# A change to a kernel

A Trainium2 kernel in raw Bass. Each change is traced through the code before it is run; then its result is given, and at the end why.

## The inputs

From the reference program:

~~~python
D_MODEL = 1024
BATCH = 1
SEQ = 128
DEPTH = 2
DEC_BATCH = 1
DEC_SEQ = 512
PAST_LEN = 256
GRID_W = 64
MLA_HEADS = D_MODEL // 128
MLA_NOPE = 64
MLA_ROPE = 32
MLA_V = 64
MLA_Q_RANK = 384
MLA_KV_RANK = 256
ROPE_BASE = 10000.0
Q_BLOCK = 128
HG_HEADS = D_MODEL // 256
HG_DK = 64
HG_DV = 64
HG_CHUNK = 16
HG_Z_CLIP = 60.0
MASK_NEG = -1e30
RW_HEADS = D_MODEL // 256
RW_HD = 64
RW_W_RANK = 64
RW_A_RANK = 64
RW_G_RANK = 128
RW_GN_EPS = 64e-5
N_EXPERTS = 16
EXPERT_FF = 1024
EC_FACTOR = 2
MLA_WIDTH = MLA_HEADS * MLA_V
HG_KW = HG_HEADS * HG_DK
HG_WIDTH = HG_HEADS * HG_DV
RW_WIDTH = RW_HEADS * RW_HD
MIX_WIDTH = MLA_WIDTH + HG_WIDTH + RW_WIDTH
MLA_COLS = MLA_Q_RANK + MLA_KV_RANK + MLA_ROPE
HG_COLS = 3 * HG_KW + 2 * HG_WIDTH
RW_COLS = 3 * RW_WIDTH + 2 * RW_W_RANK + 2 * RW_A_RANK + RW_G_RANK
IN_COLS = MLA_COLS + HG_COLS + RW_COLS
DEEPNORM_ALPHA = (2 * DEPTH) ** 0.25
DEEPNORM_BETA = (8 * DEPTH) ** -0.25
LN_EPS = 1e-5
RMS_EPS = 1e-6
~~~

The reference program's inputs, by name, type and shape:

~~~text
x_prompt: float32 [1, 128, 1024]
x_sample: float32 [1, 512, 1024]
cache_ckv: float32 [1, 2, 256, 256]
cache_krope: float32 [1, 2, 256, 32]
state_hgrn: float32 [1, 2, 2, 4, 64, 64]
state_rwkv: float32 [1, 2, 2, 4, 64, 64]
c: float32 [1, 1024]
c_ctx: float32 [1024]
ada_w: float32 [2, 1024, 6144]
ada_b: float32 [2, 6144]
w_in: float32 [2, 1024, 3104]
mla_q_norm: float32 [2, 384]
mla_w_uq: float32 [2, 384, 768]
mla_kv_norm: float32 [2, 256]
mla_w_ukv: float32 [2, 256, 1024]
hg_lb_logits: float32 [2, 2, 256]
hg_norm: float32 [2, 256]
rw_mu: float32 [2, 2, 1152]
rw_w0: float32 [2, 2, 256]
rw_w2: float32 [2, 2, 64, 256]
rw_a0: float32 [2, 2, 256]
rw_a2: float32 [2, 2, 64, 256]
rw_g2: float32 [2, 128, 256]
rw_k_k: float32 [2, 256]
rw_k_a: float32 [2, 256]
rw_r_k: float32 [2, 256]
rw_gn_w: float32 [2, 256]
rw_gn_b: float32 [2, 256]
w_out: float32 [2, 1024, 1024]
ln_g: float32 [2, 2, 1024]
ln_b: float32 [2, 2, 1024]
router: float32 [2, 1024, 16]
ex_w1: float32 [2, 16, 1024, 1024]
ex_w3: float32 [2, 16, 1024, 1024]
ex_w2: float32 [2, 16, 1024, 1024]
~~~

## The kernel

This version passes the check below. Parts that the changes do not touch are left out, as marked.

~~~python
from contextlib import ExitStack
import numpy as np
import concourse.bass as bass
from concourse import mybir
F32 = mybir.dt.float32
U32 = mybir.dt.uint32
ALU = mybir.AluOpType
ACT = mybir.ActivationFunctionType
AX = mybir.AxisListType.X
P = 128
DEPTH, DM, NPR, NSM = 2, 1024, 128, 512
NTOK = NPR + NSM
TILES = NTOK // P
KD = DM // P
PAST = 256
GRID_W = 64
NH, NOPE, ROPE, DV = 8, 64, 32, 64
QK = NOPE + ROPE
QR, KVR = 384, 256
MLA_COLS = QR + KVR + ROPE
HH, HD = 4, 64
HG0 = MLA_COLS
RW0 = HG0 + 5 * HH * HD
NRW = 9
# ... lines 25 to 27 left out
WIDE = 96
ORDER = (((0, CAPS, 0, 1), (CAPS, CAP, CAPS, 0)), ((0, CAPS, WIDE - CAPS, 1), (CAPS, CAP, 0, 0)))
C = 64
NCH = NTOK // C
ARENA = 40600
LV = 7
# ... lines 34 to 40 stand in the diff
    return n + 1 + (n >= NPR)
def constants():
# ... lines 43 to 46 left out
    for j in range(LV):
        h = 1 << j
        same = s // (2 * h) == t // (2 * h)
# ... lines 50 to 55 stand in the diff
        strict, incl = ((a < b), (a <= b)) if d == 0 else ((a > b), (a >= b))
        for r in range(2):
            rwm[r * C:(r + 1) * C, d, :C] = strict
            rwm[r * C:(r + 1) * C, d, C:] = incl
    bds = m[:, 1:7].sum(1).transpose(2, 0, 1)
    blk = (s // C == t // C).astype(np.float32)
# ... lines 62 to 77 left out
    reset[:, 0, 0::C] = 0
    reset[:, 1, C - 1::C] = 0
# ... lines 80 to 92 stand in the diff
def layout(i):
    f = lambda n: np.asarray(i[n])
# ... lines 95 to 102 stand in the diff
        "cvec": np.stack([f("c_ctx").reshape(KD, P), f("c").reshape(KD, P)], -1).transpose(1, 0, 2),
        "ada_w": f("ada_w"), "ada_b": f("ada_b"),
# ... lines 105 to 107 left out
        "w_uv": ukv[..., 1, :].reshape(DEPTH, 2, P, NH * DV).transpose(0, 2, 1, 3),
        "c_ckv": f("cache_ckv").reshape(DEPTH, PAST, KVR), "c_kr": f("cache_krope").reshape(DEPTH, PAST, ROPE),
# ... lines 110 to 117 stand in the diff
        "s_rw": f("state_rwkv").reshape(DEPTH, 2, HH, HD, HD).transpose(0, 1, 2, 4, 3).reshape(DEPTH, 2, 2, P, HD),
        "w_out": f("w_out"), "ln_g": f("ln_g"), "ln_b": f("ln_b"),
# ... lines 120 to 128 left out
class Chain:
    def __init__(self, eng, sem, at=0):
        self.eng, self.sem, self.n = eng, sem, at
    def add(self, ins):
        self.n += 1
        ins.then_inc(self.sem, 1)
        return self.n
    def join(self):
        self.eng.wait_ge(self.sem, self.n)
    def link(self, ins):
        self.add(ins)
        self.join()
def program(nc, d, o, taps=(), depth=DEPTH, stop=99):
    ctx = ExitStack()
    used = []
    with ctx:
        def sb(name, shape, dt=F32):
            return ctx.enter_context(nc.sbuf_tensor(name, shape, dt))
# ... lines 147 to 151 left out
        ident = sb("ident_sb", [P, P])
        hgm = sb("hgm_sb", [P, 2, (LV + 1) * P])
        rwm = sb("rwm_sb", [P, 2, P])
        bds = sb("bds_sb", [P, 2, P])
        blk = sb("blk_sb", [P, P])
# ... lines 157 to 160 left out
        lball = sb("lball", [P, DEPTH, 4])
        lb = sb("lb_sb", [P, 4])
# ... lines 163 to 169 stand in the diff
        mod_d = nc.dram_tensor("mod_d", (2, 6, KD, P), F32, kind="Internal").ap()
        h2_d = nc.dram_tensor("h2_d", (NTOK, DM), F32, kind="Internal").ap()
        def part(at, *shape, rows=P, dt=F32):
            n = int(np.prod(shape))
            v = arena[0:rows, at:at + n]
            if dt != F32:
                v = v.bitcast(dt)
            if len(shape) > 1:
                names = "abcdef"[:len(shape)]
                v = v.rearrange(f"p ({' '.join(names)}) -> p {' '.join(names)}", **dict(zip(names, shape)))
            return v, at + n
        hT, a0 = part(0, KD, NTOK)
# ... lines 182 to 188 stand in the diff
            c = Chain(eng, chains[kind], count[kind])
            return c
        def done(kind, c):
            count[kind] = c.n
        S = {n: sem(n) for n in ("ld_const", "tap", "st_y")}
        S.update({n: ctx.enter_context(nc.semaphore(n)) for n in ("ld_x0", "ld_x1") + EXPERT_WEIGHT_SEMS})
        with nc.Block() as block:
# ... lines 196 to 199 left out
            def _(sp):
                for dst, src in ((ident, "ident"), (blk, "blk"), (rot, "rot")):
                    sp.dma_start(dst[:, :], d[src]).then_inc(S["ld_const"], 16)
                sp.dma_start(hgm[:, :, :].rearrange("p a b -> p (a b)"), d["hgm"]).then_inc(S["ld_const"], 16)
                sp.dma_start(rwm[:, :, :].rearrange("p a b -> p (a b)"), d["rwm"]).then_inc(S["ld_const"], 16)
                sp.dma_start(bds[:, :, :].rearrange("p a b -> p (a b)"), d["bds"]).then_inc(S["ld_const"], 16)
# ... lines 206 to 208 left out
                sp.dma_start(lg.rearrange("p a b -> p (a b)"), d["lb"]).then_inc(S["ld_const"], 16)
# ... lines 210 to 250 left out
        e = Shared()
        e.nc, e.d, e.o, e.x, e.ident, e.hgm = nc, d, o, x, ident, hgm
# ... lines 253 to 259 stand in the diff
        with nc.Fori(0, depth) as l:
            e.l = l
            last = []
# ... lines 263 to 294 left out
def phase_modulation(e):
    nc, d, l, S = e.nc, e.d, e.l, e.S
# ... lines 297 to 302 left out
    ps = e.ps
    with nc.Block() as block:
        @block.sync
        def _(sp):
            e.clear_last(sp)
            sp.dma_start(brow, d["ada_b"][l].rearrange("(o n) -> o n", o=1).to_broadcast([2, 6 * DM])).then_inc(S["ld_adab"], 16)
            for n in range(NB):
                if n >= RING:
                    sp.wait_ge(S["ada_ps"], n - RING + 1)
                sp.dma_start(slot[:, n % RING], d["ada_w"][l].rearrange("(k p) n -> p k n", p=P)[:, :, n * 512:(n + 1) * 512]
# ... lines 313 to 319 stand in the diff
            sp.dma_start(mt, e.mod_d.rearrange("g s k p -> (g s k) p")).then_inc(S["mod_in"], 16)
            sp.wait_ge(S["ld_par"], 32)
        @block.tensor
        def _(pe):
# ... lines 324 to 333 left out
            nc.tensor.transpose(ps[:, 0, 0:96], mt, e.ident[0:96, 0:96]).then_inc(S["modt"], 1)
# ... lines 335 to 352 left out
def phase_project(e):
# ... lines 354 to 360 stand in the diff
    groups += [("T", c, g) for c in range(NT) for g in (1, 0)]
    groups += [("tok", t, s) for t in range(TILES) for s in range(3)]
    with nc.Block() as block:
# ... lines 364 to 373 left out
        def _(pe):
            for n, (kind, a, b) in enumerate(groups):
# ... lines 376 to 380 left out
                if kind == "x":
                    for k in range(4):
                        kk = 4 * b + k
# ... lines 384 to 397 left out
        def place(n):
# ... lines 399 to 405 stand in the diff
            return dst, ps[:, n % 8, 0:c1 - c0]
        @block.scalar
        def _(act):
            for n in range(0, len(groups), 2):
                act.wait_ge(S["pj_ps"], n + 1)
                kind, a, b = groups[n]
                if kind == "x":
                    g = 1 if a else 0
                    for k in range(4):
                        kk = 4 * b + k
                        i = nc.scalar.activation(e.hT[:, kk, a * P:(a + 1) * P], ps[:, n % 8, k * P:(k + 1) * P], ACT.Identity,
                                                 bias=e.modc[:, g, 0, kk:kk + 1], scale=e.modc[:, g, 1, kk:kk + 1])
                else:
                    dst, src = place(n)
# ... lines 420 to 445 left out
def phase_attention(e):
    nc, d, o, l, S, ps, tok = e.nc, e.d, e.o, e.l, e.S, e.ps, e.tok
# ... lines 448 to 466 left out
    units = [(h, t) for h in range(NH) for t in range(TILES)]
    U = len(units)
# ... lines 469 to 472 left out
    with nc.Block() as block:
# ... lines 474 to 543 left out
            def scores(i):
                h, t = units[i]
                if t == 0:
                    pe.wait_ge(S["qk_free"], 5 * (h + 1))
                    pe.wait_ge(S["k_rope"], 1)
                if i >= 2:
                    pe.wait_ge(S["sc_exp"], i - 1)
                elif i == 0:
                    pe.wait_ge(S["v_ev"], KT)
                c0, c1 = keys(t)
                m = nc.tensor.matmul(ps[:, 2 * (i % 2), 0:min(512, c1 - c0)], QT[:, h % 2, t * P:(t + 1) * P],
                                     Kh[:, h % 2, c0:min(c0 + 512, c1)], start=True, stop=True)
                if c1 - c0 > 512:
                    m = nc.tensor.matmul(ps[:, 2 * (i % 2) + 1, 0:c1 - c0 - 512], QT[:, h % 2, t * P:(t + 1) * P],
                                         Kh[:, h % 2, c0 + 512:c1], start=True, stop=True)
                m.then_inc(S["sc_ps"], 1)
# ... lines 560 to 654 left out
        def _(dve):
# ... lines 656 to 675 left out
            def rotate(h):
# ... lines 677 to 683 left out
                nc.vector.tensor_tensor(QT[NOPE:QK, b, NPR:NTOK], QT[NOPE:QK, b, NPR:NTOK], r1, ALU.add).then_inc(S["qk_free"], 1)
# ... lines 685 to 700 left out
            for i, (h, t) in enumerate(units):
# ... lines 702 to 711 left out
                src = ps[:, 4:6, :].rearrange("p a b -> p (a b)")
                nc.vector.tensor_copy(pT[:, i % 2, 0:c1 - c0], src[:, 0:c1 - c0]).then_inc(S["pt_sb"], 1)
# ... lines 714 to 781 stand in the diff
                             Sfin[:, dr]).then_inc(S["st_state"], 16)
            sp.wait_ge(S["st_state"], 32)
# ... lines 784 to 823 stand in the diff
                pool.wait_ge(S["lv1"], k)
# ... lines 825 to 994 stand in the diff
    "rw_kmax", "rw_krt", "rw_kn", "rw_kd", "rw_bon", "rw_E", "rw_ex", "rw_pre", "rw_G0", "rw_G", "m_ps", "l_ps",
# ... lines 996 to 999 left out
def phase_rwkv(e):
    nc, d, o, l, S, ps = e.nc, e.d, e.o, e.l, e.S, e.ps
    R = slice(0, NTOK)
    HI, LO = slice(C, P), slice(0, C)
    kk, z = e.part(e.a0, 2, NTOK)
# ... lines 1005 to 1018 left out
    Sfin, z = e.part(z, 4, 2, HD)
    yst0 = z
    Yst, z = e.part(z, 2, TILES, HH, P)
    sq, _ = e.part(yst0, NCH * HH * HD, rows=C)
# ... lines 1023 to 1030 left out
    ys, _ = e.part(e.a2, NCH, HH * HD, rows=C)
    mid, z = e.part(z, 4, NCH)
    end, z = e.part(z, 4, NCH)
# ... lines 1034 to 1037 left out
    rs, z = e.part(z, NCH * HH, rows=C)
# ... lines 1039 to 1057 left out
    with nc.Block() as block:
# ... lines 1059 to 1147 left out
                c.link(nc.gpsimd.tensor_scalar(by_chunk(T[:, 1, R]), KB[:, dp, :, 1, :], -1.0, col("ka", p), ALU.add, ALU.mult))
# ... lines 1149 to 1158 left out
                nc.gpsimd.tensor_scalar(F[:, 6 + p, R], F[:, 6 + p, R], col("rk", p), None, ALU.mult).then_inc(S["rw_bon"], 1)
# ... lines 1160 to 1329 left out
        def _(dve):
# ... lines 1331 to 1338 left out
                    v.add(nc.vector.scalar_tensor_tensor(F[:, c, c0:c1], e.rwT[:, c, q0:q0 + c1 - c0], col("mu0", c), F[:, c, c0:c1],
                                                         ALU.mult, ALU.add))
# ... lines 1341 to 1344 left out
                    v.add(nc.vector.scalar_tensor_tensor(F[:, c, c0:c1], e.rwT[:, c, q0:q0 + c1 - c0], col("mu1", c), F[:, c, c0:c1],
                                                         ALU.mult, ALU.add))
# ... lines 1347 to 1350 left out
                nc.vector.tensor_scalar(kk[:, p, R], F[:, 2 + p, R], col("kk", p), None, ALU.mult).then_inc(S["rw_k0"], 1)
# ... lines 1352 to 1439 left out
            for s, chunks in enumerate(steps):
# ... lines 1441 to 1453 left out
                if s == 1:
                    v.link(nc.vector.tensor_copy(Sm, S0b))
                    dve.sem_inc(S["rw_sfin"], 1)
                dve.sem_inc(S["sm"], 1)
                for dr in range(2):
                    dst = ys[:, chunks[dr], :]
                    src = ps[LO, 5, dr * 4 * HD:(dr + 1) * 4 * HD]
# ... lines 1461 to 1465 left out
                dve.sem_inc(S["y_ev"], 1)
            yv = ys.rearrange("p c (h v) -> p (c h) v", v=HD)
            col3 = lambda a: a.rearrange("p (n o) -> p n o", o=1).to_broadcast([C, NCH * HH, HD])
            row3 = lambda i: e.prow[LO, i:i + 1, :].to_broadcast([C, NCH, HH * HD])
# ... lines 1470 to 1472 left out
            dve.sem_inc(S["gn_c"], 1)
            dve.wait_ge(S["gn_sq"], 1)
            v.link(nc.vector.reduce_sum(rs, sq.rearrange("p (n v) -> p n v", v=HD), AX))
            dve.sem_inc(S["gn_var"], 1)
# ... lines 1477 to 1484 stand in the diff
            v.link(nc.vector.tensor_tensor(Vv, Vv, col3(mu), ALU.mult))
# ... lines 1486 to 1489 left out
            dve.sem_inc(S["rw_out"], 1)
            e.done("dve", v)
def norm_steps(e, pre, src, brow, gb, y, st, src_ready, src_sem):
    nc, S, x = e.nc, e.S, e.x
    def vector(dve, v):
        dve.wait_ge(S[pre + "ld"], 32)
        for t in range(TILES):
# ... lines 1497 to 1505 left out
            if src_sem:
                dve.sem_inc(S[src_sem], 1)
# ... lines 1508 to 1512 left out
            dve.sem_inc(S[pre + "var"], 1)
# ... lines 1514 to 1516 left out
            dve.sem_inc(S[pre + "nm"], 1)
    def scalar(act):
        for t in range(TILES):
            act.wait_ge(S[pre + "var"], t + 1)
            nc.scalar.activation(st[:, t, 14:15], st[:, t, 13:14], ACT.Sqrt, bias=e.eps[:, 1:2]).then_inc(S[pre + "sd"], 1)
# ... lines 1522 to 1544 left out
    nc, d, l, S, ps = e.nc, e.d, e.l, e.S, e.ps
# ... lines 1546 to 1635 left out
    nc, d, l, S, ps = e.nc, e.d, e.l, e.S, e.ps
    mem = expert_memory(e)
    iu, iota, iP, gP, iC, gC = (mem[k] for k in ("iu", "iota", "iP", "gP", "iC", "gC"))
    hT, z = e.part(0, KD, NTOK)
# ... lines 1640 to 1648 left out
    NG = 2 * TILES
# ... lines 1650 to 1746 left out
    nc, d, l, S, ps = e.nc, e.d, e.l, e.S, e.ps
# ... lines 1748 to 1751 left out
    hT = (hA, hB[:, :, P - WIDE:])
# ... lines 1753 to 1880 left out
            def add(i):
                for k, (t, h) in enumerate(blocks):
                    dve.wait_ge(S["sp_ps"], i * 10 + (k + 1))
                    nc.vector.tensor_tensor(yacc[:, t, h * 512:(h + 1) * 512], yacc[:, t, h * 512:(h + 1) * 512], ps[:, 6 + h, :],
                                            ALU.add).then_inc(S["sc_ev"], 1)
# ... lines 1886 to 1909 left out
    nc, S = e.nc, e.S
# ... lines 1911 to 1955 left out
~~~

## The check

Each version is built for the chip and then run in the instruction-level simulator with its race detector on. The run must end, and the outputs must be finite and agree with the reference within bounds. A version can fail by a data race, a semaphore race, a deadlock, NaN or inf, wrong values, a read of memory that it has not written, or a refusal by the build. The simulator fills memory that was never written with NaN and refuses most reads of bytes that still belong to an earlier tile. The race detector takes semaphore waits and drains, with what follows from them, as order. Queue order serves between TensorE's matmuls and transposes, except in the row-tile case below; on another engine it does not order a compute instruction's write after an earlier compute instruction's read, whatever the distance. It also counts as data races, when nothing orders them, two engines on one PSUM bank and 32-partition quadrant, reads included; two matmuls from different row tiles of one tiling mode into one bank and quadrant; and two Pool instructions in which different Q7 cores both read or both write the same 16 partitions, the cores being counted from each operand's start partition. A wait on an engine's compute instruction covers its earlier compute instructions. Most reads of SBUF or PSUM bytes last written under another tensor's name are refused, padding included.

## Change 1, to the kernel above

~~~diff
--- before.py
+++ after.py
@@ -34,7 +34,7 @@
 ALPHA = float((2 * DEPTH) ** 0.25)
 SCALE = float(QK) ** -0.5
 PAD = NTOK + 3
-TOKC = MLA_COLS + 2 * HH * HD
+TOKC = MLA_COLS + HH * HD
 HGT = 6
 WRING = 6
 def pad_at(n):
@@ -50,6 +50,8 @@
         m[0, j + 1] = same & (s % (2 * h) < h) & (t % (2 * h) >= h)
         m[1, j + 1] = m[0, j + 1].T
     hgm = m.transpose(2, 0, 1, 3).reshape(P, 2 * (LV + 1) * P)
+    far = [[i[(i % (2 << j) >= 1 << j) != (d == 1)] for j in range(LV)] for d in range(2)]
+    hgf = np.stack([np.concatenate([m[d, 0]] + [m[d, j + 1][:, far[d][j]] for j in range(LV)], 1) for d in range(2)], 1)
     rwm = np.zeros((P, 2, P), np.float32)
     a, b = np.arange(C)[:, None], np.arange(C)[None, :]
     for d in range(2):
@@ -80,13 +82,14 @@
     iota = np.broadcast_to(np.arange(NTOK, dtype=np.float32), (P, NTOK))
     base = np.broadcast_to(np.where(np.arange(CAP) < CAPS, NPR, 0).astype(np.float32), (NE, CAP))
     return {
-        "ident": np.eye(P, dtype=np.float32), "hgm": hgm, "rwm": rwm.reshape(P, -1), "bds": bds.reshape(P, -1),
+        "ident": np.eye(P, dtype=np.float32), "hgm": hgm, "hgf": hgf, "rwm": rwm.reshape(P, -1), "bds": bds.reshape(P, -1),
         "blk": blk, "rope": rope.reshape(QK, -1), "rot": rot, "reset": reset.reshape(P, -1), "iota": iota,
         "base": base,
     }
 PC = {}
 _n = 0
-for _name, _w in (("qn", 3), ("mu0", 9), ("mu1", 9), ("w0", 4), ("a0", 4), ("kk", 2), ("ka", 2), ("rk", 2)):
+for _name, _w in (("qn", 3), ("mu0", 9), ("mu1", 9), ("w0", 4), ("a0", 4), ("kk", 2), ("ka", 2), ("rk", 2),
+                   ("hn", 2)):
     PC[_name] = _n
     _n += _w
 NPC = _n
@@ -95,8 +98,9 @@
     cols = lambda a: a.reshape(DEPTH, -1, P).transpose(0, 2, 1)
     w = f("w_in").reshape(DEPTH, KD, P, -1)
     tch = [HG0 + P * n for n in (0, 1)] + [HG0 + 2 * HH * HD + P * n for n in range(4)] + [RW0 + P * n for n in range(NRW)]
+    tch += [HG0 + 4 * HH * HD + P * n for n in (0, 1)]
     w_t = np.stack([w[:, :, :, c:c + P] for c in tch], 1).transpose(0, 1, 3, 2, 4)
-    tok = np.concatenate([w[..., :MLA_COLS], w[..., HG0 + 256:HG0 + 512], w[..., HG0 + 1024:HG0 + 1280]], -1)
+    tok = np.concatenate([w[..., :MLA_COLS], w[..., HG0 + 256:HG0 + 512]], -1)
     ukv = f("mla_w_ukv").reshape(DEPTH, 2, P, NH, 2, NOPE)
     out = {
         "x": np.concatenate([f("x_prompt").reshape(NPR, DM), f("x_sample").reshape(NSM, DM)], 0),
@@ -110,8 +114,8 @@
         "lb": f("hg_lb_logits").reshape(DEPTH * 4, P).T,
         "pcol": np.concatenate([cols(f(n)) for n in
                                 ("mla_q_norm",)] + [cols(f("rw_mu")[:, 0]), cols(f("rw_mu")[:, 1])] +
-                               [cols(f(n)) for n in ("rw_w0", "rw_a0", "rw_k_k", "rw_k_a", "rw_r_k")], -1),
-        "prow": np.concatenate([f(n) for n in ("mla_kv_norm", "hg_norm", "rw_gn_w", "rw_gn_b")], -1),
+                               [cols(f(n)) for n in ("rw_w0", "rw_a0", "rw_k_k", "rw_k_a", "rw_r_k", "hg_norm")], -1),
+        "prow": np.concatenate([f(n) for n in ("mla_kv_norm", "rw_gn_w", "rw_gn_b")], -1),
         "w_wa": np.stack([f("rw_w2"), f("rw_a2")], 1).reshape(DEPTH, 2, P, HH * HD).transpose(0, 2, 1, 3),
         "w_g2": f("rw_g2"),
         "s_hg": f("state_hgrn").reshape(DEPTH, 2, 2, P, HD),
@@ -163,7 +167,7 @@
         oml = sb("oml", [P, 4])
         modc = sb("modc", [P, 2, 6, KD])
         pcol = sb("pcol_sb", [P, NPC])
-        prow = sb("prow_sb", [P, 4, 256])
+        prow = sb("prow_sb", [P, 3, 256])
         eps = sb("eps_sb", [P, 3])
         arena = sb("arena", [P, ARENA])
         ps = ctx.enter_context(nc.psum_tensor("ps", [P, 8, 512], F32))
@@ -182,7 +186,8 @@
         mixT = hT
         hgT, a1 = part(a0, HGT, NTOK)
         rwT, a2 = part(a1, NRW, PAD)
-        tok, FREE = part(a2, TILES, TOKC)
+        tok, z = part(a2, TILES, TOKC)
+        gT, FREE = part(z, 2, NTOK)
         chains = {k: sem(k + "_chain") for k in ("dve", "act", "pool", "pe")}
         count = dict.fromkeys(chains, 0)
         def chain(kind, eng):
@@ -253,7 +258,7 @@
         e.rwm, e.bds, e.blk, e.rope, e.rot, e.reset = rwm, bds, blk, rope, rot, reset
         e.scT, e.lball, e.lb, e.oml, e.modc, e.pcol = scT, lball, lb, oml, modc, pcol
         e.prow, e.eps, e.ps, e.mod_d, e.h2_d, e.part = prow, eps, ps, mod_d, h2_d, part
-        e.hT, e.mixT, e.hgT, e.rwT, e.tok, e.a0 = hT, mixT, hgT, rwT, tok, a0
+        e.hT, e.mixT, e.hgT, e.rwT, e.tok, e.gT, e.a0 = hT, mixT, hgT, rwT, tok, gT, a0
         e.a1, e.a2, e.FREE, e.chains, e.count, e.chain = a1, a2, FREE, chains, count, chain
         e.done = done
         clear_all()
@@ -313,7 +318,7 @@
                              ).then_inc(S[f"ld_ada{n % RING}"], 16)
             sp.dma_start(e.pcol[:, :], d["pcol"][l]).then_inc(S["ld_par"], 16)
             sp.dma_start(e.prow[:, :, :].rearrange("p a b -> p (a b)"),
-                         d["prow"][l].rearrange("(o n) -> o n", o=1).to_broadcast([P, 1024])).then_inc(S["ld_par"], 16)
+                         d["prow"][l].rearrange("(o n) -> o n", o=1).to_broadcast([P, 3 * 256])).then_inc(S["ld_par"], 16)
             sp.wait_ge(S["ada_row"], NB)
             sp.dma_start(e.mod_d.rearrange("g s k p -> g (s k p)"), mrow).then_inc(S["mod_out"], 16)
             sp.wait_ge(S["mod_out"], 16)
@@ -354,7 +359,7 @@
     nc, d, l, S, ps = e.nc, e.d, e.l, e.S, e.ps
     tokw, z = e.part(e.FREE, KD, TOKC)
     ring, z = e.part(z, WRING, KD, P)
-    NT = HGT + NRW
+    NT = HGT + NRW + 2
     spans = ((0, 512), (512, MLA_COLS), (MLA_COLS, TOKC))
     groups = [("x", t, h) for t in range(TILES) for h in range(2)]
     NX = len(groups)
@@ -399,7 +404,12 @@
             kind, a, b = groups[n]
             if kind == "T":
                 c0, c1 = (NPR, NTOK) if b else (0, NPR)
-                dst = e.hgT[:, a, c0:c1] if a < HGT else e.rwT[:, a - HGT, pad_at(c0):pad_at(c0) + c1 - c0]
+                if a < HGT:
+                    dst = e.hgT[:, a, c0:c1]
+                elif a < HGT + NRW:
+                    dst = e.rwT[:, a - HGT, pad_at(c0):pad_at(c0) + c1 - c0]
+                else:
+                    dst = e.gT[:, a - HGT - NRW, c0:c1]
             else:
                 c0, c1 = spans[b]
                 dst = e.tok[:, a, c0:c1]
@@ -714,68 +724,90 @@
             output(U - 1)
             e.done("dve", v)
 HGRN_SEMS = (
-    "st_state", "ld_hg", "hg_q", "hg_z", "hg_e", "hg_prep", "lv0", "lv1", "at_ps", "at_sb", "oh_ps", "ou_sb",
-    "kr_ps", "kr_sb", "kv_ps", "st_new", "hg_state", "hg_o", "hg_sq", "hg_ss", "hg_rt", "hg_on", "ho_ps", "ho_ev",
+    "st_state", "ld_hg", "hg_mask", "hg_zero", "hg_q", "hg_z", "hg_e", "hg_prep", "hg_kl0", "lv0", "lv1", "at_ps", "at_sb",
+    "oh_ps", "ou_sb", "kr_ps", "kr_sb", "kv_ps", "st_new", "hg_state", "hg_g", "hg_o", "hg_sq", "hg_ss", "hg_rt", "hg_on",
 )
 def phase_hgrn(e):
     nc, d, o, l, S, ps, tok = e.nc, e.d, e.o, e.l, e.S, e.ps, e.tok
+    HP = P // 2
     q = e.hgT[:, 0:2, :]
     f = e.hgT[:, 2:6, :]
-    vcol, gcol = MLA_COLS, MLA_COLS + HH * HD
+    qz = e.mixT[:, 4:8, :].rearrange("p (a b) n -> p a b n", a=2)
+    oT = tok[:, :, 0:2 * P].rearrange("p t (a n) -> p t a n", a=2)
+    vcol = MLA_COLS
     kT, z = e.part(e.FREE, 4, NTOK)
-    QL, KL, Pb, Rb, KRt, Sst = [], [], [], [], [], []
+    QL, QF, KL, KR, Pb, Rb, KRt, Sst = [], [], [], [], [], [], [], []
     for _ in range(2):
-        v, z = e.part(z, LV + 1, 2, P); QL.append(v)
-        v, z = e.part(z, LV, 2, P); KL.append(v)
+        v, z = e.part(z, LV, 2, 2, HP); QL.append(v)
+        v, z = e.part(z, 2, P); QF.append(v)
+        v, z = e.part(z, LV - 1, 2, P); KL.append(v)
+        v, z = e.part(z, 2, P); KR.append(v)
         v, z = e.part(z, 2, P); Pb.append(v)
         v, z = e.part(z, 2, P); Rb.append(v)
         v, z = e.part(z, 2, P); KRt.append(v)
-        v, z = e.part(z, 2, 2, HD); Sst.append(v)
+        v, z = e.part(z, 2, 2, 2, HD); Sst.append(v)
     Sfin, z = e.part(z, 2, 2, HD)
     Ft, z = e.part(z, 2 * TILES, 2)
-    am, z = e.part(z, 2, (LV + 1) * P)
-    oS, z = e.part(z, TILES, HH * HD)
-    ssq, z = e.part(z, TILES * HH)
+    am, z = e.part(z, 2, 4 * (LV + 2) * HP)
+    hgf, z = e.part(z, 2, (LV + 2) * HP)
     assert z <= ARENA, z
+    sq = kT[:, 0:2, :].rearrange("p a n -> p (a n)").rearrange("p (t a n) -> p t a n", t=TILES, a=2)
+    rs = kT[:, 2:4, :]
+    og = am[:, 0, 0:2 * NTOK].rearrange("p (a n) -> p a n", a=2)
     units = [(0, 0), (0, 1), (1, 0), (4, 1), (2, 0), (3, 1), (3, 0), (2, 1), (4, 0), (1, 1)]
     U = len(units)
     last = ((4, 0), (1, 1))
-    def levels(eng, c, u):
+    NG = 5
+    parts = ((0, P), (P, NTOK))
+    def halves(a, h, s):
+        return a.rearrange("p a (n s h) -> p a n s h", s=2, h=h)[:, :, :, s, :]
+    def levels(eng, c, u, tile_free):
         t, dr = units[u]
         cols = slice(t * P, (t + 1) * P)
-        Pd, Rd = Pb[dr], Rb[dr]
+        Pd, Rd, k = Pb[dr], Rb[dr], kT[:, 2 * dr:2 * dr + 2, cols]
         c.add(eng.tensor_copy(Pd, f[:, 2 * dr:2 * dr + 2, cols]))
         c.link(eng.memset(Rd, 1.0))
+        yield
         near, far = (0, 1) if dr == 0 else (1, 0)
-        yield
-        for j in range(LV + 1):
+        for j in range(LV):
             h = 1 << j
-            i = c.add(eng.tensor_tensor(QL[dr][:, j], q[:, :, cols], Pd, ALU.mult))
-            yield
+            n = P // (2 * h)
+            for a in range(2):
+                c.add(eng.tensor_tensor(
+                    QL[dr][:, j, a].rearrange("p b (n h) -> p b n h", h=h),
+                    qz[:, a, :, cols].rearrange("p b (n s h) -> p b n s h", s=2, h=h)[:, :, :, far, :],
+                    halves(Pd, h, far)[:, a:a + 1].to_broadcast([P, 2, n, h]), ALU.mult))
+                yield
             if j:
-                c.add(eng.tensor_tensor(KL[dr][:, j - 1], kT[:, 2 * dr:2 * dr + 2, cols], Rd, ALU.mult))
+                c.add(eng.tensor_tensor(halves(KL[dr][:, j - 1], h, near), halves(k, h, near), halves(Rd, h, near), ALU.mult))
                 yield
             c.join()
-            if j == LV:
-                end = P - 1 if dr == 0 else 0
-                c.link(eng.tensor_copy(Ft[:, u, :], Pd[:, :, end:end + 1].rearrange("p a b -> p (a b)")))
-                break
-            Pv = Pd.rearrange("p a (n s h) -> p a n s h", s=2, h=h)
-            Rv = Rd.rearrange("p a (n s h) -> p a n s h", s=2, h=h)
-            n = P // (2 * h)
             edge = h - 1 if dr == 0 else 0
-            c.link(eng.tensor_tensor(Rv[:, :, :, near, :], Rv[:, :, :, near, :],
-                                     Pv[:, :, :, far, edge:edge + 1].to_broadcast([P, 2, n, h]), ALU.mult))
+            c.link(eng.tensor_tensor(halves(Rd, h, near), halves(Rd, h, near),
+                                     halves(Pd, h, far)[:, :, :, edge:edge + 1].to_broadcast([P, 2, n, h]), ALU.mult))
             yield
-            c.link(eng.tensor_tensor(Pv[:, :, :, far, :], Pv[:, :, :, far, :],
-                                     Pv[:, :, :, near, edge:edge + 1].to_broadcast([P, 2, n, h]), ALU.mult))
+            c.link(eng.tensor_tensor(halves(Pd, h, far), halves(Pd, h, far),
+                                     halves(Pd, h, near)[:, :, :, edge:edge + 1].to_broadcast([P, 2, n, h]), ALU.mult))
             yield
+        tile_free()
+        end = P - 1 if dr == 0 else 0
+        c.add(eng.tensor_copy(Ft[:, u, :], Pd[:, :, end:end + 1].rearrange("p a b -> p (a b)")))
+        c.add(eng.tensor_tensor(KR[dr], k, Rd, ALU.mult))
+        yield
+        c.link(eng.tensor_tensor(QF[dr], q[:, :, cols], Pd, ALU.mult))
+    def bank(g):
+        w = 512 if g < 4 else 256
+        return ps[:, g, 0:w], slice(512 * g, 512 * g + w)
     with nc.Block() as block:
         @block.sync
         def _(sp):
             e.clear_last(sp)
+            sp.dma_start(hgf, d["hgf"]).then_inc(S["hg_mask"], 16)
+            sp.wait_ge(S["hg_zero"], 1)
             for dr in range(2):
-                sp.dma_start(Sst[dr][:, 1], d["s_hg"][l, dr].rearrange("a p v -> p a v")).then_inc(S["ld_hg"], 16)
+                for b in range(2):
+                    sp.dma_start(Sst[dr][b * HD:(b + 1) * HD, 1, :, b, :],
+                                 d["s_hg"][l, dr, :, b * HD:(b + 1) * HD, :].rearrange("a p v -> p a v")).then_inc(S["ld_hg"], 16)
             sp.wait_ge(S["hg_state"], 2)
             for dr in range(2):
                 sp.dma_start(o["n_hg"][0, l, dr].rearrange("(a b) k v -> a (b k) v", a=2).rearrange("a p v -> p a v"),
@@ -784,40 +816,51 @@
         @block.scalar
         def _(act):
             a = e.chain("act", act)
-            nc.scalar.activation(q, q, ACT.Silu).then_inc(S["hg_q"], 1)
-            a.add(nc.scalar.activation(tok[:, :, gcol:gcol + HH * HD], tok[:, :, gcol:gcol + HH * HD], ACT.Silu))
-            act.wait_ge(S["hg_z"], 1)
-            nc.scalar.activation(kT, f, ACT.Exp, scale=-1.0).then_inc(S["hg_e"], 1)
+            for i, (c0, c1) in enumerate(parts):
+                act.wait_ge(S["hg_z"], i + 1)
+                a.add(nc.scalar.activation(kT[:, :, c0:c1], f[:, :, c0:c1], ACT.Sigmoid, scale=-1.0))
+                a.join()
+                nc.scalar.activation(f[:, :, c0:c1], f[:, :, c0:c1], ACT.Sigmoid).then_inc(S["hg_e"], 1)
+                if i == 0:
+                    act.wait_ge(S["hg_zero"], 2)
+                for b in range(2):
+                    r = slice(b * HD, (b + 1) * HD)
+                    a.add(nc.scalar.activation(qz[r, :, b, c0:c1], q[r, :, c0:c1], ACT.Silu))
+                a.join()
+                nc.scalar.activation(q[:, :, c0:c1], q[:, :, c0:c1], ACT.Silu).then_inc(S["hg_q"], 1)
             for u, (t, dr) in enumerate(units):
                 if (t, dr) in last:
                     continue
                 act.wait_ge(S["kr_ps"], u + 1)
                 if u >= 2:
                     act.wait_ge(S["kv_ps"], u - 1)
-                nc.scalar.activation(KRt[dr], ps[:, 6, 0:2 * P].rearrange("p (a b) -> p a b", a=2), ACT.Copy
+                nc.scalar.activation(KRt[dr], ps[:, 7, 0:2 * P].rearrange("p (a b) -> p a b", a=2), ACT.Copy
                                      ).then_inc(S["kr_sb"], 1)
+            nc.scalar.activation(e.gT, e.gT, ACT.Silu).then_inc(S["hg_g"], 1)
             act.wait_ge(S["hg_o"], 1)
-            nc.scalar.activation(QL[0][:, 0:5].rearrange("p a b c -> p (a b c)"), oS.rearrange("p a b -> p (a b)"),
-                                 ACT.Square).then_inc(S["hg_sq"], 1)
-            act.wait_ge(S["hg_ss"], 1)
-            nc.scalar.activation(ssq, ssq, ACT.Sqrt, bias=e.eps[:, 0:1], scale=1.0 / HD).then_inc(S["hg_rt"], 1)
-            for t in range(TILES):
-                act.wait_ge(S["ho_ps"], t + 1)
-                nc.scalar.activation(e.mixT[:, 4:6, t * P:(t + 1) * P], ps[:, t % 4, 0:2 * P].rearrange("p (k n) -> p k n", k=2),
-                                     ACT.Copy).then_inc(S["ho_ev"], 1)
+            nc.scalar.activation(sq, oT, ACT.Square).then_inc(S["hg_sq"], 1)
+            for p in range(2):
+                act.wait_ge(S["hg_ss"], p + 1)
+                nc.scalar.activation(rs[:, p, :], ps[:, 2 * p:2 * p + 2, :].rearrange("p a b -> p (a b)")[:, 0:NTOK], ACT.Sqrt,
+                                     bias=e.eps[:, 0:1], scale=1.0 / HD).then_inc(S["hg_rt"], 1)
             e.done("act", a)
         @block.gpsimd
         def _(pool):
             c = e.chain("pool", pool)
-            pool.wait_ge(S["hg_prep"], 1)
-            pool.wait_ge(S["hg_q"], 1)
+            nc.gpsimd.memset(qz, 0.0).then_inc(S["hg_zero"], 1)
+            nc.gpsimd.memset(KL[0], 0.0).then_inc(S["hg_kl0"], 1)
+            c.add(nc.gpsimd.memset(KL[1], 0.0))
+            c.join()
             k = 0
             for u, (t, dr) in enumerate(units):
                 if dr == 0:
                     continue
+                if k < 2:
+                    pool.wait_ge(S["hg_prep"], k + 1)
+                    pool.wait_ge(S["hg_q"], k + 1)
                 if k:
-                    pool.wait_ge(S["oh_ps"], HH * (u - 1))
-                for _ in levels(nc.gpsimd, c, u):
+                    pool.wait_ge(S["at_ps"], NG * (u - 1))
+                for _ in levels(nc.gpsimd, c, u, lambda: pool.wait_ge(S["oh_ps"], u - 1) if k else None):
                     pass
                 k += 1
                 nc.gpsimd.memset(Rb[1][:, 0, 0:1], 1.0).then_inc(S["lv1"], 1)
@@ -825,170 +868,175 @@
             e.done("pool", c)
         @block.tensor
         def _(pe):
-            kr = [0]
-            def att(i):
-                u, h = divmod(i, HH)
+            def scores(u):
                 t, dr = units[u]
                 cols = slice(t * P, (t + 1) * P)
-                hp, r = h // 2, slice(HD * (h % 2), HD * (h % 2) + HD)
-                if h == 0:
-                    pe.wait_ge(S[f"lv{dr}"], u // 2 + 1)
-                if i >= 2:
-                    pe.wait_ge(S["at_sb"], i - 1)
-                for j in range(LV + 1):
-                    lhs = kT[r, 2 * dr + hp, cols] if j <= 1 else KL[dr][r, j - 2, hp, :]
-                    rhs = q[r, hp, cols] if j == 0 else QL[dr][r, j - 1, hp, :]
-                    m = nc.tensor.matmul(ps[:, 2 * (i % 2) + j // 4, (j % 4) * P:(j % 4 + 1) * P], lhs, rhs, start=True, stop=True)
-                m.then_inc(S["at_ps"], 1)
-            def out(i):
-                u, h = divmod(i, HH)
+                def level(hp, j, dst):
+                    nc_k = kT[:, 2 * dr + hp, cols] if j == 1 else KL[dr][:, j - 2, hp, :]
+                    return nc.tensor.matmul(dst, nc_k, QL[dr][:, j - 1, hp].rearrange("p b n -> p (b n)"), start=True, stop=True)
+                pe.wait_ge(S[f"lv{dr}"], u // 2 + 1)
+                for g in range(NG):
+                    if u:
+                        pe.wait_ge(S["at_sb"], NG * (u - 1) + g + 1)
+                    if g < 4:
+                        two = ps[:, g, :].rearrange("p (b n) -> p b n", b=2)
+                        if g % 2 == 0:
+                            nc.tensor.matmul(two[:, :, 0:P], kT[:, 2 * dr + g // 2, cols], qz[:, g // 2, :, cols], start=True, stop=True)
+                            where = ((1, P), (2, P + HP))
+                        else:
+                            where = tuple((3 + n, n * HP) for n in range(4))
+                        for j, at in where:
+                            m = level(g // 2, j, two[:, :, at:at + HP])
+                    else:
+                        for hp in range(2):
+                            m = level(hp, LV, ps[:, g, hp * P:(hp + 1) * P])
+                    m.then_inc(S["at_ps"], 1)
+            def out(u):
                 t, dr = units[u]
-                hp, r = h // 2, slice(HD * (h % 2), HD * (h % 2) + HD)
-                if h == 0 and u:
-                    pe.wait_ge(S["ou_sb"], 2 * u)
-                dst = ps[:, 4 + h % 2, hp * HD:(hp + 1) * HD]
-                pe.wait_ge(S["at_sb"], i + 1)
-                for j in range(LV + 1):
-                    m = nc.tensor.matmul(dst, am[:, i % 2, j * P:(j + 1) * P], tok[:, t, vcol + h * HD:vcol + (h + 1) * HD],
-                                         start=j == 0, stop=j == LV and t == 0)
+                k = u // 2
+                if u >= 2:
+                    pe.wait_ge(S["ou_sb"], u - 1)
                 if t:
-                    k = u // 2
-                    if h == 0:
-                        if k == 1:
-                            pe.wait_ge(S["ld_hg"], 32)
-                        else:
-                            pe.wait_ge(S["st_new"], u - 1)
-                    m = nc.tensor.matmul(dst, QL[dr][r, LV, hp, :], Sst[dr][r, k % 2, hp, :], start=False, stop=True)
+                    if k == 1:
+                        pe.wait_ge(S["ld_hg"], 64)
+                    else:
+                        pe.wait_ge(S["st_new"], u - 1)
+                for hp in range(2):
+                    whole = ps[:, 5 + u % 2, hp * P:(hp + 1) * P]
+                    if t:
+                        nc.tensor.matmul(whole, Sst[dr][:, k % 2, hp].rearrange("p b v -> p (b v)"), QF[dr][:, hp, :],
+                                         start=True, stop=False)
+                    pe.wait_ge(S["at_sb"], NG * (u + 1))
+                    for b in range(2):
+                        r = slice(b * HD, (b + 1) * HD)
+                        h = 2 * hp + b
+                        vals = tok[:, t, vcol + h * HD:vcol + (h + 1) * HD]
+                        at = 2 * hp * 512 + b * 256
+                        nc.tensor.matmul(whole[r], vals, am[:, u % 2, at:at + P], start=t == 0, stop=False)
+                        for j in range(1, LV + 1):
+                            hf = 1 << (j - 1)
+                            at = (2 * hp * 512 + b * 256 + P + (j - 1) * HP if j <= 2 else
+                                  (2 * hp + 1) * 512 + b * 256 + (j - 3) * HP if j < LV else 4 * 512 + h * HP)
+                            m = nc.tensor.matmul(whole[r].rearrange("p (n s h) -> p n s h", s=2, h=hf)[:, :, 1 - dr, :], vals,
+                                                 am[:, u % 2, at:at + HP], start=False, stop=j == LV)
                 m.then_inc(S["oh_ps"], 1)
-            for i in range(U * HH):
-                u, h = divmod(i, HH)
-                t, dr = units[u]
-                att(i)
-                if h == 0 and (t, dr) not in last:
-                    if kr[0]:
-                        pe.wait_ge(S["kr_sb"], kr[0])
+            for u, (t, dr) in enumerate(units):
+                scores(u)
+                if (t, dr) not in last:
+                    if u:
+                        pe.wait_ge(S["st_new"], u)
                     for a in range(2):
-                        m = nc.tensor.transpose(ps[:, 6, a * P:(a + 1) * P], KL[dr][:, LV - 1, a, :], e.ident[:, :])
+                        m = nc.tensor.transpose(ps[:, 7, a * P:(a + 1) * P], KR[dr][:, a, :], e.ident[:, :])
                     m.then_inc(S["kr_ps"], 1)
-                if i:
-                    out(i - 1)
-                if h == 1 and (t, dr) not in last:
-                    kr[0] += 1
-                    pe.wait_ge(S["kr_sb"], kr[0])
-                    if kr[0] > 1:
-                        pe.wait_ge(S["st_new"], kr[0] - 1)
+                if u:
+                    out(u - 1)
+                if (t, dr) not in last:
+                    pe.wait_ge(S["kr_sb"], u + 1)
                     for hh in range(HH):
-                        m = nc.tensor.matmul(ps[HD * (hh % 2):HD * (hh % 2) + HD, 7, (hh // 2) * HD:(hh // 2 + 1) * HD],
+                        m = nc.tensor.matmul(ps[HD * (hh % 2):HD * (hh % 2) + HD, 7, 2 * P + (hh // 2) * HD:2 * P + (hh // 2 + 1) * HD],
                                              KRt[dr][:, hh // 2, HD * (hh % 2):HD * (hh % 2) + HD],
                                              tok[:, t, vcol + hh * HD:vcol + (hh + 1) * HD], start=True, stop=True)
                     m.then_inc(S["kv_ps"], 1)
-            out(U * HH - 1)
-            for t in range(TILES):
-                pe.wait_ge(S["hg_on"], 1)
-                if t >= 4:
-                    pe.wait_ge(S["ho_ev"], t - 3)
-                for k in range(2):
-                    m = nc.tensor.transpose(ps[:, t % 4, k * P:(k + 1) * P], oS[:, t, k * P:(k + 1) * P], e.ident[:, :])
-                m.then_inc(S["ho_ps"], 1)
+            out(U - 1)
+            pe.wait_ge(S["hg_sq"], 1)
+            for p in range(2):
+                nc.tensor.matmul(ps[:, 2 * p, :], e.blk[:, :], sq[:, 0:4, p, :], start=True, stop=True)
+                nc.tensor.matmul(ps[:, 2 * p + 1, 0:P], e.blk[:, :], sq[:, 4, p, :], start=True, stop=True
+                                 ).then_inc(S["hg_ss"], 1)
         @block.vector
         def _(dve):
             v = e.chain("dve", dve)
-            nc.vector.tensor_scalar(f, f, 60.0, -60.0, ALU.min, ALU.max).then_inc(S["hg_z"], 1)
-            dve.wait_ge(S["hg_e"], 1)
-            v.link(nc.vector.tensor_scalar(f, kT, 1.0, None, ALU.add))
-            v.link(nc.vector.reciprocal(f, f))
-            v.link(nc.vector.tensor_tensor(kT, kT, f, ALU.mult))
-            for c in range(4):
-                v.add(nc.vector.scalar_tensor_tensor(f[:, c, :], kT[:, c, :], e.lb[:, c:c + 1], f[:, c, :], ALU.mult, ALU.add))
-            v.join()
-            for c in range(4):
-                m = nc.vector.tensor_scalar(kT[:, c, :], kT[:, c, :], e.oml[:, c:c + 1], None, ALU.mult)
-                if c < 3:
-                    v.add(m)
-            v.join()
-            m.then_inc(S["hg_prep"], 1)
-            dve.wait_ge(S["hg_prep"], 1)
-            dve.wait_ge(S["hg_q"], 1)
+            for c0, c1 in parts:
+                nc.vector.tensor_scalar(f[:, :, c0:c1], f[:, :, c0:c1], 60.0, -60.0, ALU.min, ALU.max).then_inc(S["hg_z"], 1)
+                if c0 == 0:
+                    for dr in range(2):
+                        v.add(nc.vector.memset(Sst[dr], 0.0))
+                    v.join()
+                    dve.sem_inc(S["hg_zero"], 1)
+            def prepare(i):
+                c0, c1 = parts[i]
+                dve.wait_ge(S["hg_e"], i + 1)
+                for c in range(4):
+                    v.add(nc.vector.tensor_scalar(f[:, c, c0:c1], f[:, c, c0:c1], e.oml[:, c:c + 1], e.lb[:, c:c + 1], ALU.mult, ALU.add))
+                    v.add(nc.vector.tensor_scalar(kT[:, c, c0:c1], kT[:, c, c0:c1], e.oml[:, c:c + 1], None, ALU.mult))
+                v.join()
+                dve.sem_inc(S["hg_prep"], 1)
             def run_levels(u):
-                if u:
-                    dve.wait_ge(S["oh_ps"], HH * (u - 1))
-                for _ in levels(nc.vector, v, u):
+                if u < 4:
+                    dve.wait_ge(S["hg_q"], u // 2 + 1)
+                if u == 0:
+                    dve.wait_ge(S["hg_kl0"], 1)
+                for _ in levels(nc.vector, v, u, lambda: dve.wait_ge(S["oh_ps"], u - 1) if u else None):
                     yield
                 nc.vector.memset(Rb[0][:, 0, 0:1], 1.0).then_inc(S["lv0"], 1)
                 dve.wait_ge(S["lv0"], u // 2 + 1)
             def collect(u):
                 t, dr = units[u]
-                dve.wait_ge(S["oh_ps"], HH * (u + 1))
-                seen = t in [x for x, _ in units[:u]]
-                if seen:
-                    dve.wait_ge(S["ou_sb"], 2 * u)
-                for b in range(2):
-                    src = ps[:, 4 + b, 0:2 * HD].rearrange("p (a v) -> p a v", a=2)
-                    dst = oS[:, t, :].rearrange("p (a b v) -> p a b v", a=2, b=2)[:, :, b, :]
-                    if seen:
-                        nc.vector.tensor_tensor(dst, dst, src, ALU.add).then_inc(S["ou_sb"], 1)
-                    else:
-                        nc.vector.tensor_copy(dst, src).then_inc(S["ou_sb"], 1)
+                dve.wait_ge(S["oh_ps"], u + 1)
+                src = ps[:, 5 + u % 2, 0:2 * P].rearrange("p (a n) -> p a n", a=2)
+                if t in [x for x, _ in units[:u]]:
+                    dve.wait_ge(S["ou_sb"], u)
+                    nc.vector.tensor_tensor(oT[:, t], oT[:, t], src, ALU.add).then_inc(S["ou_sb"], 1)
+                else:
+                    nc.vector.tensor_copy(oT[:, t], src).then_inc(S["ou_sb"], 1)
+            def state(u):
+                t, dr = units[u]
+                k = u // 2
+                dve.wait_ge(S["kv_ps"], u + 1)
+                dve.wait_ge(S[f"lv{dr}"], k + 1)
+                src = ps[:, 7, 2 * P:2 * P + 2 * HD].rearrange("p (a b) -> p a b", a=2)
+                if t == 0:
+                    v.link(nc.vector.tensor_copy(Sfin[:, dr], src))
+                    dve.sem_inc(S["hg_state"], 1)
+                else:
+                    dve.wait_ge(S["ld_hg"], 64)
+                    for a in range(2):
+                        for b in range(2):
+                            r = slice(b * HD, (b + 1) * HD)
+                            v.add(nc.vector.scalar_tensor_tensor(Sst[dr][r, (k + 1) % 2, a, b], Sst[dr][r, k % 2, a, b],
+                                                                 Ft[r, u, a:a + 1], src[r, a], ALU.mult, ALU.add))
+                    v.join()
+                dve.sem_inc(S["st_new"], 1)
+            prepare(0)
             for _ in run_levels(0):
                 pass
-            ns = 0
+            prepare(1)
+            dve.wait_ge(S["hg_mask"], 16)
+            nxt = None
             for u, (t, dr) in enumerate(units):
-                nxt = run_levels(u + 1) if dr == 1 and u + 1 < U else None
-                for h in range(HH):
-                    i = u * HH + h
-                    dve.wait_ge(S["at_ps"], i + 1)
-                    if i >= 2:
-                        dve.wait_ge(S["oh_ps"], i - 1)
-                    nc.vector.tensor_tensor(am[:, i % 2, :], ps[:, 2 * (i % 2):2 * (i % 2) + 2, :].rearrange("p a b -> p (a b)"),
-                                            e.hgm[:, dr, :], ALU.mult).then_inc(S["at_sb"], 1)
-                    if h == 0 and u:
-                        collect(u - 1)
-                    if h == 2 and (t, dr) not in last:
-                        ns += 1
-                        dve.wait_ge(S["kv_ps"], ns)
-                        v.join()
-                        if dr == 0:
-                            dve.wait_ge(S["lv0"], u // 2 + 1)
-                        else:
-                            dve.wait_ge(S["lv1"], u // 2 + 1)
-                        k = u // 2
-                        src = ps[:, 7, 0:2 * HD].rearrange("p (a b) -> p a b", a=2)
-                        if t == 0:
-                            m = nc.vector.tensor_copy(Sfin[:, dr], src)
-                            m.then_inc(S["st_new"], 1)
-                            dve.wait_ge(S["st_new"], ns)
-                            dve.sem_inc(S["hg_state"], 1)
-                        else:
-                            dve.wait_ge(S["ld_hg"], 32)
-                            dve.wait_ge(S["st_new"], ns - 1)
-                            for a in range(2):
-                                m = nc.vector.scalar_tensor_tensor(Sst[dr][:, (k + 1) % 2, a], Sst[dr][:, k % 2, a],
-                                                                   Ft[:, u, a:a + 1], src[:, a], ALU.mult, ALU.add)
-                                if a == 0:
-                                    v.add(m)
-                            v.join()
-                            m.then_inc(S["st_new"], 1)
-                    if nxt and h < HH - 1:
-                        for _ in range(12):
-                            if next(nxt, "end") == "end":
-                                nxt = None
-                                break
-                if nxt:
+                for g in range(NG):
+                    dve.wait_ge(S["at_ps"], NG * u + g + 1)
+                    if g == 0 and u >= 2:
+                        dve.wait_ge(S["oh_ps"], u - 1)
+                    src, at = bank(g)
+                    m0, m1, rep = ((0, 256, 2), (256, 512, 2))[g % 2] if g < 4 else (512, 576, 4)
+                    nc.vector.tensor_tensor(am[:, u % 2, at].rearrange("p (b n) -> p b n", b=rep), src.rearrange("p (b n) -> p b n", b=rep),
+                                            hgf[:, dr:dr + 1, m0:m1].to_broadcast([P, rep, m1 - m0]), ALU.mult
+                                            ).then_inc(S["at_sb"], 1)
+                if dr == 0 and u + 2 < U:
+                    nxt = run_levels(u + 2)
+                    for _ in range(14):
+                        next(nxt)
+                if u:
+                    collect(u - 1)
+                if (t, dr) not in last:
+                    state(u)
+                if dr == 1 and nxt:
                     for _ in nxt:
                         pass
+                    nxt = None
             collect(U - 1)
-            dve.wait_ge(S["ou_sb"], 2 * U)
+            dve.wait_ge(S["ou_sb"], U)
             dve.sem_inc(S["hg_o"], 1)
-            ov = oS.rearrange("p t (h v) -> p (t h) v", v=HD)
-            dve.wait_ge(S["hg_sq"], 1)
-            nc.vector.reduce_sum(ssq, QL[0][:, 0:5].rearrange("p a b c -> p (a b c)").rearrange("p (n v) -> p n v", v=HD), AX
-                                 ).then_inc(S["hg_ss"], 1)
-            v.link(nc.vector.tensor_tensor(oS, oS, e.prow[:, 1:2, :].to_broadcast([P, TILES, HH * HD]), ALU.mult))
-            v.link(nc.vector.tensor_tensor(oS, oS, tok[:, :, gcol:gcol + HH * HD], ALU.mult))
-            dve.wait_ge(S["hg_rt"], 1)
-            v.link(nc.vector.reciprocal(ssq, ssq))
-            nc.vector.tensor_tensor(ov, ov, ssq.rearrange("p (n o) -> p n o", o=1).to_broadcast([P, TILES * HH, HD]), ALU.mult
-                                    ).then_inc(S["hg_on"], 1)
+            dve.wait_ge(S["hg_g"], 1)
+            tiled = lambda a: a.rearrange("p (t n) -> p t n", t=TILES)
+            for p in range(2):
+                v.add(nc.vector.scalar_tensor_tensor(tiled(og[:, p, :]), tiled(e.gT[:, p, :]), e.pcol[:, PC["hn"] + p:PC["hn"] + p + 1],
+                                                     oT[:, :, p, :], ALU.mult, ALU.mult))
+            for p in range(2):
+                dve.wait_ge(S["hg_rt"], p + 1)
+                v.link(nc.vector.reciprocal(rs[:, p, :], rs[:, p, :]))
+                nc.vector.tensor_tensor(e.mixT[:, 4 + p, :], og[:, p, :], rs[:, p, :], ALU.mult).then_inc(S["hg_on"], 1)
             e.done("dve", v)
 RWKV_SEMS = (
     "ld_rw", "rw_om", "rw_f0", "rw_feat", "rw_th", "rw_k0", "rw_ksq", "lo_ps", "lo_ev", "vt_ps", "vt_ev", "kn_ps",
@@ -1477,8 +1525,8 @@
             dve.wait_ge(S["gn_rt"], 1)
             v.link(nc.vector.reciprocal(rs, rs))
             v.link(nc.vector.tensor_tensor(yv, yv, col3(rs), ALU.mult))
-            v.link(nc.vector.tensor_tensor(ys, ys, row3(2), ALU.mult))
-            v.link(nc.vector.tensor_tensor(ys, ys, row3(3), ALU.add))
+            v.link(nc.vector.tensor_tensor(ys, ys, row3(1), ALU.mult))
+            v.link(nc.vector.tensor_tensor(ys, ys, row3(2), ALU.add))
             dve.wait_ge(S["bo_ps"], 1)
             v.link(nc.vector.tensor_copy(mu, ps[LO, 7, 0:NCH * HH]))
             Vv = Vc.rearrange("p c (h v) -> p (c h) v", v=HD)
~~~

### Trace

1. The diff, hunk by hunk.
 - `TOKC` falls from 1184 to 928. `hgf` is a new [128, 2, 576] constant.
 - `pcol` gains two `hn` columns. `prow` loses a row, so the rwkv indices 2 and 3 become 1 and 2.
 - `w_t` gains two gate chunks, and `gT` is placed after `tok`. `NT` becomes 17, with a third case in `place`.
 - `phase_hgrn` is rewritten. Banks 0-4 hold scores, 5-6 outputs, and 7 transposes plus state products. `mixT[:, 4:8]` serves as `qz`.
 - New semaphores are `hg_mask`, `hg_zero`, `hg_kl0` and `hg_g`. The `ho_*` pair goes.

2. Does the arena hold the layout? Words: `hT` 5120, `hgT` 3840, `rwT` 9 x 643 = 5787, `tok` 5 x 928 = 4640, `gT` 1280. `FREE` is 20667, and the old value was 14747 + 5920 = 20667 too.
 - In HGRN, `kT` adds 2560, reaching 23227. Each direction takes 1792 + 256 + 1536 + 4 x 256 + 512 = 5120, so two reach 33467.
 - `Sfin` 256, `Ft` 20, `am` 2 x 4 x 9 x 64 = 4608 and `hgf` 1152 give 39503 words, or 158012 bytes of 162400. It fits.

3. Do the constant and parameter indices agree? `m[d, 0]` is 128 columns and seven half-width masks add 448, making 576 = (LV + 2) * 64. The definition of `i` in `constants` is left out.
 - The `hg_norm` columns are appended last, as `("hn", 2)` is. `prow` is now kv_norm, gn_w, gn_b, which matches `row3(1)` and `row3(2)`; the broadcast is 3 * 256.
 - Gate columns start at HG0 + 1024 in both `tch` and the old `tok`.

4. Projection: there are 10 + 34 + 15 = 59 groups. The last span is 672 to 928, 256 wide, inside a bank. `gT` chunks write [128, 128] or [128, 512]. The ring's lines are left out and take `NT` from above.

5. Do score banks get reused too early? `scores(u)` waits `at_sb >= NG * (u - 1) + g + 1`. For u = 1, g = 0 that is 1, the mask of unit 0, bank 0; for u = 9, g = 4 it is 45, unit 8's last mask. Each bank is free before its rewrite.
 - `am[:, u % 2]` is rewritten after `oh_ps >= u - 1`, which is `out(u - 2)`.
 - Mask columns agree with `out`: j = 1, 2 at 128 and 192 of bank 2hp, j = 3..6 in bank 2hp + 1, j = 7 at 2048 + 64h.

6. Does accumulation survive two groups in one bank? In `out`, hp = 0 completes all its matmuls before hp = 1 starts. A start clears the bits of the whole bank over the quadrants it writes but leaves the data, as the Trainium skill's PSUM page states. The finished hp = 0 sums stay. Within hp, the 128-column start precedes the strided additions, and for t = 0 each b starts its own two quadrants.
 - Bank 5 + u % 2 is guarded by `ou_sb >= u - 1`: out(2) needs collect(0).

7. Bank 7: transposes of u wait `st_new >= u`, ACT copies after `kr_ps >= u + 1`, PE multiplies after `kr_sb >= u + 1`, and DVE reads after `kv_ps >= u + 1`. Units 8 and 9 are the skipped ones, so all four counts run 1 to 8 without a gap.

8. Can the levels overwrite live operands? DVE starts `run_levels(u + 2)` only after the masks of u, hence after `at_ps` 5(u + 1), so `QL[0]` and `KL[0]` have been read. `KR` and `QF` follow `tile_free`; for unit 2 that is `oh_ps >= 1`, out(0). Fourteen steps of the generator stay well before it. Pool at u = 3 waits `at_ps` 10 and `oh_ps` 2. No cycle shows: out(u) needs only unit u's masks, the earlier state and scores(u + 1), whose levels were drained earlier.

9. Is zeroed memory ordered before its writers? `hg_kl0` guards `KL[0]`; `KL[1]` is joined on Pool. `hg_zero` has two sources. Pool: `memset(qz, 0.0).then_inc(S["hg_zero"], 1)`. DVE, after clearing both `Sst` and joining: `dve.sem_inc(S["hg_zero"], 1)`.
 - ACT waits for 2 before it writes `qz`, the full total, so its order holds.
 - Sync has `sp.wait_ge(S["hg_zero"], 1)` and then DMAs the states into `Sst[dr][..., 1, :, b, :]`.

10. Does value 1 name the DVE clear? Nothing orders Pool's memset against DVE's increment. Pool waits on nothing before its memset in this block, and DVE clears `Sst` without waiting on Pool. Either increment can be the first.
 - If Pool's lands first, 0 becomes 1 and sync issues four state loads while `memset(Sst[dr], 0.0)` may still be pending; a zero could land over slot 1.
 - Is there another guard on sync? The only line between is the `hgf` DMA, whose `hg_mask` is waited only by DVE, later. No line closes this.
 - Sizes do not settle it: Pool clears 2560 elements per partition, while DVE clamps 512 and clears two tiles of 512. The Trainium skill describes engines as independent processors that synchronise through semaphores only.

11. Remaining counts: `ld_hg` receives four DMAs and is waited at 64, the full sum. `hg_prep` and `hg_q` are each raised by one engine in order. `st_state` reaches 32 as waited.

12. Tail: `sq` and `rs` reuse `kT` and `og` reuses `am[:, 0]`, all after `hg_o`, which follows the last `oh_ps`. Banks 0-3 are written after `hg_sq`, and ACT reads bank pair 2p after `hg_ss` p + 1. `mixT[:, 4 + p]` is written after PE and, through `lv1`, Pool have finished with `qz`. This part is ordered.

13. Weighing: the fault is sync's wait for 1 on `hg_zero`, which two unordered engines raise. The ambiguity of the wait exists on every schedule. The write-write conflict on `Sst` follows from it, plainest where Pool's increment arrives first. The expected report is therefore a semaphore race on `hg_zero`, met at the start of `phase_hgrn` in the first layer, with a data race on `Sst` as the alternative.

Verdict before the run: it fails with a semaphore race (chance of passing: 5 in 100).

### Result

The version failed with a semaphore race.

~~~text
SemaphoreRace: SP (I-9625) waits for semaphore $166 hg_zero >= 1, which can be met by Pool (I-3182) (incremented it to 1) and also by DVE (I-4181) (incremented it to 2): on hardware the wait may pass after either.
~~~

## Trying a fix

Step 10 found this fault. SP's wait `hg_zero >= 1` (I-9625) accepts either increment: Pool's (I-3182) to 1 after clearing `qz`, or DVE's (I-4181) to 2 after clearing `Sst`. The repair must make the wait include DVE's; 2 is the full total.

~~~diff
--- before.py
+++ after.py
@@ -804,5 +804,5 @@
             e.clear_last(sp)
             sp.dma_start(hgf, d["hgf"]).then_inc(S["hg_mask"], 16)
-            sp.wait_ge(S["hg_zero"], 1)
+            sp.wait_ge(S["hg_zero"], 2)
             for dr in range(2):
                 for b in range(2):
~~~

Only two increments reach `hg_zero`, so the value 2 needs both, and the four state loads then follow the clear of `Sst`. Neither Pool's `memset` nor DVE's clear waits for those loads, so no cycle arises, and ACT already waits for 2. The remaining risk is a second fault in the rewritten phase, such as in the bank traffic or the strided accumulation, that the early race report hid; the printed counts show none. Chance of passing: 85 in 100.

The patched version passed the check.

The run confirms that a wait for both increments removes the race on `hg_zero`, and that no second fault shows in the check; the patched version was not run on a chip. The patch cures the fault, with a little more order than needed: sync's four state loads now also wait for Pool's `memset(qz, 0.0)`, which they do not touch, so that overlap is given up. An additional semaphore raised by DVE after `v.join()`, for sync alone, would avoid it.

## Why change 1 failed

The rule comes from the message: a wait is a semaphore race when increments of different engines can each meet it, with nothing ordering those increments against each other or after the wait. A wait for the full count is not such a case, since it needs every increment in whichever order they come.

The kernel before the change loaded all 128 partitions of `Sst[dr][:, 1]` with no clear, so these loads needed no such wait. The change introduced both the clear and the shared count.

A chip would be exposed too. The Trainium skill's overview says engines run in parallel and synchronise only through semaphores, so the DMA may be issued while the clear is pending, and a later zero may overwrite the initial state in slot 1. Actual corruption was not run.

The trace in hindsight. Step 10 decided it.

Step 8 has one false claim, "out(u) needs only unit u's masks, the earlier state and scores(u + 1)". `out(u)` also waits `ou_sb >= u - 1` for u >= 2, which `collect(u - 2)` meets, so no cycle follows.

Step 3 leaves the definition of `i` to unprinted lines, and step 4 the ring.

The `Sst` data race of step 13 was not reported separately; the patched version removes its cause, since the count of 2 includes DVE's clear. Its pass settles, for the simulator, the doubts about space, banks and deadlock.

To carry over. When a semaphore is raised by more than one engine, test each wait below the full count: if another engine's increment, ordered neither after the wait nor after the increments it is meant to count, can meet it in their place, the wait does not order the intended producer. Check this especially for a clear followed by a DMA into the same tile.
